# A change to a kernel

A Trainium2 kernel in raw Bass. Each change is traced through the code before it is run; then its result is given, and at the end why.

## The inputs

From the reference program:

~~~python
D_MODEL = 1024
BATCH = 1
SEQ = 256
DEPTH = 2
D_RNN = D_MODEL
RG_HEADS = 4
RG_BLOCK = D_RNN // RG_HEADS
RG_CONV_WIDTH = 4
RG_C = 8.0
D_CONV = D_MODEL
CONV_KERNEL = 31
D_FF = D_MODEL * 7 // 2
N_EXPERTS = 8
TOP_K = 2
D_FF_EXPERT = D_MODEL * 7 // 2
RMS_EPS = 1e-6
LN_EPS = 1e-5
kernel_name = "hybrid_rglru_conformer_moe_trunk"
_drawn_inputs = setup_inputs
def setup_inputs(seed: int = 0) -> dict:
    key = jax.random.key(seed)
    ks = jax.random.split(key, 32)
    f32 = jnp.float32
    n_even = (DEPTH + 1) // 2
    n_odd = DEPTH // 2
    def nrm(k, shape, fan_in):
        return jax.random.normal(k, shape, f32) * (fan_in ** -0.5)
    def small(k, shape, scale=0.02):
        return jax.random.normal(k, shape, f32) * scale
    u = jax.random.uniform(ks[11], (n_even, D_RNN), f32, minval=0.9, maxval=0.999)
    rec_lambda = jnp.log(u) - jnp.log1p(-u)
    return {
        "x": jax.random.normal(ks[0], (BATCH, SEQ, D_MODEL), f32),
        "norm_mix": 1.0 + small(ks[1], (DEPTH, D_MODEL)),
        "norm_ffn": 1.0 + small(ks[2], (DEPTH, D_MODEL)),
        "norm_out": 1.0 + small(ks[3], (D_MODEL,)),
        "rec_w_in": nrm(ks[4], (n_even, D_MODEL, 2 * D_RNN), D_MODEL),
        "rec_conv_w": nrm(ks[5], (n_even, RG_CONV_WIDTH, D_RNN), RG_CONV_WIDTH),
        "rec_conv_b": small(ks[6], (n_even, D_RNN)),
        "rec_gate_a_w": nrm(ks[7], (n_even, RG_HEADS, RG_BLOCK, RG_BLOCK), RG_BLOCK),
        "rec_gate_a_b": small(ks[8], (n_even, RG_HEADS, RG_BLOCK)),
        "rec_gate_x_w": nrm(ks[9], (n_even, RG_HEADS, RG_BLOCK, RG_BLOCK), RG_BLOCK),
        "rec_gate_x_b": small(ks[10], (n_even, RG_HEADS, RG_BLOCK)),
        "rec_lambda": rec_lambda,
        "rec_w_out": nrm(ks[12], (n_even, D_RNN, D_MODEL), D_RNN),
        "ffn_w_gate_up": nrm(ks[13], (n_even, D_MODEL, 2 * D_FF), D_MODEL),
        "ffn_w_down": nrm(ks[14], (n_even, D_FF, D_MODEL), D_FF),
        "cnv_w_pw1": nrm(ks[15], (n_odd, D_MODEL, 2 * D_CONV), D_MODEL),
        "cnv_b_pw1": small(ks[16], (n_odd, 2 * D_CONV)),
        "cnv_dw_w": nrm(ks[17], (n_odd, CONV_KERNEL, D_CONV), CONV_KERNEL),
        "cnv_dw_b": small(ks[18], (n_odd, D_CONV)),
        "cnv_ln_g": 1.0 + small(ks[19], (n_odd, D_CONV)),
        "cnv_ln_b": small(ks[20], (n_odd, D_CONV)),
        "cnv_w_pw2": nrm(ks[21], (n_odd, D_CONV, D_MODEL), D_CONV),
        "cnv_b_pw2": small(ks[22], (n_odd, D_MODEL)),
        "moe_router": nrm(ks[23], (n_odd, D_MODEL, N_EXPERTS), D_MODEL),
        "moe_w_gate_up": nrm(ks[24], (n_odd, N_EXPERTS, D_MODEL, 2 * D_FF_EXPERT), D_MODEL),
        "moe_w_down": nrm(ks[25], (n_odd, N_EXPERTS, D_FF_EXPERT, D_MODEL), D_FF_EXPERT),
    }
def setup_inputs(seed=0):
    import zlib
    import numpy as np
    out = dict(_drawn_inputs(seed))
    spreads = {}
    factors = {'norm_out': 27.07,
     'rec_gate_a_b': 8.0,
     'rec_gate_x_b': 8.0,
     'cnv_ln_b': 2.967,
     'cnv_b_pw1': 3.46,
     'cnv_dw_b': 2.718,
     'cnv_ln_g': 2.818}
    for name, (base, spread) in spreads.items():
        noise = np.random.default_rng([zlib.crc32(name.encode()), seed]).standard_normal(out[name].shape)
        drawn = base * np.exp(spread * noise) if base else spread * noise
        out[name] = __import__('jax').numpy.asarray(drawn.astype(out[name].dtype))
    for name, factor in factors.items():
        out[name] = (out[name] * factor).astype(out[name].dtype)
    return out
~~~

## The kernel

This version passes the check below. Parts that the changes do not touch are left out, as marked.

~~~python
import concourse.bass as bass
from concourse import mybir
from contextlib import ExitStack
F32 = mybir.dt.float32
F32R = mybir.dt.float32r
I32 = mybir.dt.int32
ACT = mybir.ActivationFunctionType
ALU = mybir.AluOpType
AX = mybir.AxisListType
P = 128
D = 1024
SEQ = 256
TT = SEQ // P
KT = D // P
FF = D * 7 // 2
NC = 512
NB = FF // NC
HEADS = 4
NE = 8
REC_TAPS = 4
DW_TAPS = 31
RMS_EPS = 1e-6
LN_EPS = 1e-5
RAW = 6
PARTS = 3
UNIT = 2048
BLOCK_UNITS = 6
EXPERT_UNITS = NB * BLOCK_UNITS
V_MIX, V_FFN, V_CW, V_CB, V_GA, V_GX, V_LAM = 0, 2, 4, 8, 9, 10, 11
V_PW, V_DW, V_DWB, V_LNG, V_LNB = 12, 14, 45, 46, 47
NV = 48
U_IN = 0
U_GATES = 6
U_Y1 = 8
U_OUT = 10
U_FFN = 14
U_PW1 = U_FFN + EXPERT_UNITS
U_PW2 = U_PW1 + 8
U_MOE = U_PW2 + 4
N_UNITS = U_MOE + NE * EXPERT_UNITS
TURN_BANKS = ((0, 1, 2, 3), (0, 2, 1, 3), (4, 6, 5, 7))
LAST_BANKS = (6, 0)
PE_TAPS = (14, 15)
PE_TAP_LIST = [(k, i) for k in range(KT) for i in range(PE_TAPS[k // 4])]
def build(nc, A, out):
    ctx = ExitStack()
    with ctx:
        def sem(name):
            return ctx.enter_context(nc.semaphore(name))
        def sb(name, shape, dt=F32, stack=ctx):
            return stack.enter_context(nc.sbuf_tensor(name, shape, dt))
# ... lines 52 to 66 left out
            with ExitStack() as s2:
                normed = sb("normed_a", [P, TT, D], F32, s2)
            rtmp = sb("rtmp", [P, KT, SEQ], F32, s)
            xpad = sb("xpad", [P, KT, REC_TAPS - 1 + SEQ], F32, s)
            xc = sb("xc", [P, KT, SEQ], F32, s)
            xc_hi = sb("xc_hi", [P, KT, SEQ], F32R, s)
            xc_lo = sb("xc_lo", [P, KT, SEQ], F32R, s)
            yb = sb("yb", [P, KT, SEQ], F32, s)
            rg = sb("rg", [P, KT, SEQ], F32, s)
            ig = sb("ig", [P, KT, SEQ], F32, s)
            root = sb("root", [P, KT, SEQ], F32, s)
            sp = sb("sp", [P, 8, KT], F32, s)
        with ExitStack() as s:
            normed_f = sb("normed_f", [P, TT, D], F32, s)
            sil = sb("sil", [P, TT, NC], F32, s)
            hid = sb("hid", [P, TT, NC], F32, s)
            ht_hi = sb("ht_hi", [P, TT, 4, P], F32R, s)
            ht_lo = sb("ht_lo", [P, TT, 4, P], F32R, s)
            logit_rows = sb("logit_rows", [NE, SEQ], F32, s)
            grow = sb("grow", [P, D], F32, s)
            xs_hi = sb("xs_hi", [P, TT, D], F32R, s)
            xs_lo = sb("xs_lo", [P, TT, D], F32R, s)
            xe_hi = sb("xe_hi", [P, KT, P], F32R, s)
            xe_lo = sb("xe_lo", [P, KT, P], F32R, s)
            pick = sb("pick", [P, TT, P], F32R, s)
            place_e = sb("place_e", [P, TT, P], F32R, s)
            with ExitStack() as s2:
                routed_t = sb("routed_t", [P, 4, NC], F32, s2)
            ye_hi = sb("ye_hi", [P, D], F32R, s)
            ye_lo = sb("ye_lo", [P, D], F32R, s)
            zeros = sb("zeros", [P, NC], F32R, s)
            iota = sb("iota", [P, 2 * P], F32, s)
            earlier = sb("earlier", [P, NE, NE], F32, s)
            upper = sb("upper", [P, P], F32, s)
            ones = sb("ones", [P, P], F32, s)
# ... lines 102 to 112 left out
            bias_row = sb("bias_row", [P, D], F32, s)
            sig = sb("sig", [P, 4, SEQ], F32, s)
            upad = sb("upad", [P, KT, DW_TAPS - 1 + SEQ], F32, s)
            dw = sb("dw", [P, KT, SEQ], F32, s)
            sq = sb("sq", [P, KT, SEQ], F32, s)
            act_c = sb("act_c", [P, KT, SEQ], F32, s)
            z_hi = sb("z_hi", [P, KT, SEQ], F32R, s)
            z_lo = sb("z_lo", [P, KT, SEQ], F32R, s)
            diag = sb("diag", [P, 4, P], F32, s)
            mean_w = sb("mean_w", [P, P], F32, s)
            ln_var = sb("ln_var", [P, TT], F32, s)
            ln_rstd = sb("ln_rstd", [P, TT], F32, s)
            spread = sb("spread", [P, TT, P], F32, s)
            sq_sum = sb("sq_sum", [P, 2, SEQ], F32, s)
        ps = ctx.enter_context(nc.psum_tensor("ps", [P, 8, NC], F32))
        unit_landed = [sem(f"unit_landed{i}") for i in range(RAW)]
        hi_ready, lo_ready, units_used = sem("hi_ready"), sem("lo_ready"), sem("units_used")
        x_landed, vecs_landed, late_landed, out_landed = sem("x_landed"), sem("vecs_landed"), sem("late_landed"), sem("out_landed")
        gout_landed = sem("gout_landed")
        consts = sem("consts")
        vec_t, colv_ready = sem("vec_t"), sem("colv_ready")
        squares, var_ready, rstd_ready = sem("squares"), sem("var_ready"), sem("rstd_ready")
        normed_ready, norm_t = sem("normed_ready"), sem("norm_t")
        xt_hi_ready, xt_lo_ready = sem("xt_hi_ready"), sem("xt_lo_ready")
        dve_step = sem("dve_step")
        act_step = sem("act_step")
        pool_step = sem("pool_step")
        x_out = sem("x_out")
        conv_done, xc_hi_r, xc_lo_r = sem("conv_done"), sem("xc_hi_r"), sem("xc_lo_r")
        y_out, r_out, i_out, gated = sem("y_out"), sem("r_out"), sem("i_out"), sem("gated")
        lam_exp, lam_ready, tau_ready, root_ready = sem("lam_exp"), sem("lam_ready"), sem("tau_ready"), sem("root_ready")
        decay_ready = sem("decay_ready")
        lam_neg = sem("lam_neg")
        z_ready, z_hi_r, z_lo_r = sem("z_ready"), sem("z_hi_r"), sem("z_lo_r")
        res_ready = sem("res_ready")
        f_sil, f_hid, f_t, f_hthi, f_htlo = (sem(n) for n in ("f_sil", "f_hid", "f_t", "f_hthi", "f_htlo"))
        c_sig, c_u = sem("c_sig"), sem("c_u")
# ... lines 150 to 166 left out
        def tile4(ap):
            return ap.rearrange("(k p) n -> p k n", p=P)
        def slot4(t, s):
            return t[:, s, :].rearrange("p (k n) -> p k n", k=4)
        def half(mat, kh, col):
            return tile4(mat[kh * NC:(kh + 1) * NC, col:col + NC])
# ... lines 173 to 185 left out
        def _(sp_):
            sp_.dma_start(res[:, 0, :], A["x"][0][0:P, :]).then_inc(x_landed, 16)
            sp_.dma_start(res[:, 1, :], A["x"][0][P:SEQ, :]).then_inc(x_landed, 16)
            def load(base, src, rounds=0):
                slot_n = base % RAW
                if base >= RAW:
                    sp_.wait_ge(lo_ready, base - (RAW - 1) + RAW * rounds)
                dst = raw[:, slot_n, :].rearrange("p (k n) -> p k n", k=src.shape[1])
                sp_.dma_start(dst, src).then_inc(unit_landed[slot_n], 16)
            for n, src in enumerate(rec_units):
                load(n, src)
            def ffn_gate_up(side, kh, j):
                return tile4(ffn_gu[kh * NC:(kh + 1) * NC, bass.ds(side * FF + NC * j, NC)])
            def ffn_down(j, c):
                return tile4(ffn_dn[bass.ds(NC * j, NC), c * NC:(c + 1) * NC])
# ... lines 201 to 209 left out
            def gate_up(e, j, k):
                col = (k // 2) * FF
                return moe_gu[bass.ds(e, 1), (k % 2) * NC:(k % 2 + 1) * NC, bass.ds(col + NC * j, NC)].rearrange(
                    "e (k p) n -> p (e k) n", p=P)
            def down(s, c):
                return tile4(moe_dn[bass.ds(s * NC, NC), c * NC:(c + 1) * NC])
            def expert_step(e, j, first):
                s = NB * e + j
                for k in range(BLOCK_UNITS):
                    load(first - 2 + k, gate_up(e, j, k) if k < 4 else down(s - 1, k - 4), s)
            def expert_weights(first):
                for k in range(4):
                    load(first + k, gate_up(0, 0, k))
                with sp_.Fori(1, NB) as j:
                    expert_step(0, j, first)
                with sp_.Fori(1, NE) as e:
                    with sp_.Fori(0, NB) as j:
                        expert_step(e, j, first)
                for c in range(2):
                    load(first + NE * EXPERT_UNITS - 2 + c, down(NE * NB - 1, c))
# ... lines 230 to 235 left out
            for t in range(TT):
                sp_.wait_ge(out_ready, t + 1)
                sp_.dma_start(out[0, t * P:(t + 1) * P, :], normed_f[:, t, :]).then_inc(out_landed, 16)
            sp_.wait_ge(out_landed, 16 * TT)
        @block.gpsimd
        def _(pool):
# ... lines 242 to 247 left out
            def root_of_var(n):
                pool.wait_ge(var_ready, n + 1)
                nc.gpsimd.tensor_tensor(rstd[:], var[:], mhalf[:], ALU.pow).then_inc(rstd_ready, 1)
# ... lines 251 to 276 left out
        def _(act):
            act.dma_start(vec_rows[:, :], A["vectors"]).then_inc(vecs_landed, 16)
            act.dma_start(router[:, :, :], A["moe_router"][0].rearrange("(k p) e -> p k e", p=P)).then_inc(router_landed, 16)
            steps = [0]
            def link(ins):
                steps[0] += 1
                ins.then_inc(act_step, 1)
                act.wait_ge(act_step, steps[0])
            def split_hi(base, rounds=0):
                slot_n, part = base % RAW, base % PARTS
                act.wait_ge(unit_landed[slot_n], 16 * (base // RAW + 1) + 16 * rounds)
                if base >= PARTS:
                    act.wait_ge(units_used, base - (PARTS - 1) + RAW * rounds)
                nc.scalar.activation(w_hi[:, part, :], raw[:, slot_n, :], ACT.Copy).then_inc(hi_ready, 1)
            def half_squares(c, keep):
                for t in range(TT):
                    s = slice(c * NC, (c + 1) * NC)
                    nc.scalar.activation(keep[:, t, s], res[:, t, s], ACT.Square, scale=D ** -0.5,
                                         accum_out=ss[:, c, t:t + 1]).then_inc(squares, 1)
            def norm_square(n, keep):
                for c in range(2):
                    if n:
                        act.wait_ge(res_ready, 2 * (n - 1) + c + 1)
                    elif c == 0:
                        act.wait_ge(x_landed, 32)
                    half_squares(c, keep)
            def norm_hi(n, vrow):
                act.wait_ge(colv_ready, 1)
                for k in range(KT):
                    act.wait_ge(norm_t, 4 * n + k // 2 + 1)
                    nc.scalar.activation(xt_hi[:, k, :], ps[:, TURN_BANKS[n][k // 2], (k % 2) * SEQ:(k % 2 + 1) * SEQ], ACT.Copy,
                                         scale=colv[:, k, vrow:vrow + 1]).then_inc(xt_hi_ready, 1)
# ... lines 309 to 315 left out
            def x_evac(g):
                act.wait_ge(units_used, 2 * g + 2)
                b = 4 - 4 * g
                nc.scalar.activation(xpad[:, 4 * g:4 * g + 4, REC_TAPS - 1:], ps[:, b:b + 4, 0:SEQ], ACT.Copy).then_inc(x_out, 1)
            def xc_round(g):
                act.wait_ge(conv_done, g + 1)
                nc.scalar.activation(xc_hi[:, 4 * g:4 * g + 4, :], xc[:, 4 * g:4 * g + 4, :], ACT.Copy).then_inc(xc_hi_r, 1)
            def y_evac(g, used):
                act.wait_ge(units_used, used)
                b = 4 - 4 * g
                nc.scalar.activation(yb[:, 4 * g:4 * g + 4, :], ps[:, b:b + 4, 0:SEQ], ACT.Gelu_apprx_tanh).then_inc(y_out, 1)
            def gate_evac(g, dst, bank, vrow, ready):
                for k in range(4 * g, 4 * g + 4):
                    nc.scalar.activation(dst[:, k, :], ps[:, bank + k // 2, (k % 2) * SEQ:(k % 2 + 1) * SEQ], ACT.Sigmoid,
                                         bias=colv[:, k, vrow:vrow + 1]).then_inc(ready, 1)
# ... lines 331 to 338 left out
            split_hi(8)
            act.wait_ge(units_used, U_GATES + 1)
            gate_evac(0, rg, 0, V_GA, r_out)
            gate_evac(1, rg, 0, V_GA, r_out)
            split_hi(9)
            act.wait_ge(units_used, U_GATES + 2)
            gate_evac(0, ig, 4, V_GX, i_out)
            gate_evac(1, ig, 4, V_GX, i_out)
# ... lines 347 to 370 left out
            def silu_gates(j, gate_done):
                act.wait_ge(units_used, gate_done)
                for t in range(TT):
                    nc.scalar.activation(sil[:, t, :], ps[:, 2 * t, :], ACT.Silu, scale=rstd[:, t:t + 1]).then_inc(f_sil, 1)
            def round_hidden(j):
                for t in range(TT):
                    act.wait_ge(f_t, TT * j + t + 1)
                    nc.scalar.activation(ht_hi[:, t, :, :], ps[:, 2 * t + 1, :].rearrange("p (q n) -> p q n", q=4),
                                         ACT.Copy).then_inc(f_hthi, 1)
            split_hi(U_FFN + 3)
            act.wait_ge(rstd_ready, 2)
            silu_gates(0, U_FFN + 2)
            with act.Fori(1, NB) as j:
                first = U_FFN - 2
                for k in range(3):
                    split_hi(first + k, j)
                round_hidden(j - 1)
                split_hi(first + 3, j), split_hi(first + 4, j)
                silu_gates(j, first + 2 + RAW * j)
                split_hi(first + 5, j)
            split_hi(U_PW1 - 2), split_hi(U_PW1 - 1)
            round_hidden(NB - 1)
            split_hi(U_PW1), split_hi(U_PW1 + 1)
            norm_square(2, normed_c)
            act.dma_start(bias_row[:, :], A["cnv_b_pw2"][0:1, :].broadcast_to([P, D])).then_inc(late_landed, 16)
            norm_hi(2, V_MIX + 1)
            split_hi(U_PW1 + 2), split_hi(U_PW1 + 3)
            for g in range(2):
                act.wait_ge(units_used, U_PW1 + 4 * g + 2)
                for i in range(4):
                    if g:
                        act.wait_ge(c_u, i + 1)
                    nc.scalar.activation(sig[:, i, :], ps[:, i, 0:SEQ], ACT.Sigmoid,
                                         bias=colv[:, 4 * g + i, V_PW + 1:V_PW + 2]).then_inc(c_sig, 1)
                for u in range(U_PW1 + 4 + 4 * g, U_PW1 + 8 + 2 * g):
                    split_hi(u)
            for n, (k, i) in enumerate(PE_TAP_LIST):
                if n == 4:
                    split_hi(U_PW2 + 2)
                if n >= 4:
                    act.wait_ge(diag_used, n - 3)
                nc.scalar.activation(diag[:, n % 4, :], ident[:], ACT.Copy,
                                     scale=colv[:, k, V_DW + i:V_DW + i + 1]).then_inc(diag_ready, 1)
            for g in range(2):
                s = slice(4 * g, 4 * g + 4)
                act.wait_ge(centred, g + 1)
                nc.scalar.activation(sq[:, s, :], dw[:, s, :], ACT.Square).then_inc(sq_ready, 1)
            for k in range(KT):
                act.wait_ge(ln_done, k // 2 + 1)
                nc.scalar.activation(act_c[:, k, :], sq[:, k, :], ACT.Silu, scale=colv[:, k, V_LNG:V_LNG + 1],
                                     bias=colv[:, k, V_LNB:V_LNB + 1]).then_inc(silu_c, 1)
                if k % 4 == 3:
                    g = k // 4
                    s = slice(4 * g, 4 * g + 4)
                    act.wait_ge(silu_c, k + 1)
                    nc.scalar.activation(z_hi[:, s, :], act_c[:, s, :], ACT.Copy).then_inc(cz_hi, 1)
            split_hi(U_PW2 + 3)
            split_hi(U_MOE), split_hi(U_MOE + 1)
            act.wait_ge(res_ready, 5)
            half_squares(0, normed_f)
            act.wait_ge(units_used, U_MOE)
            act.dma_start(grow[:, :], A["norm_ffn"][1:2, :].broadcast_to([P, D])).then_inc(late_landed, 16)
            for b in range(4):
                if b == 2:
                    act.wait_ge(res_ready, 6)
                    half_squares(1, normed_f)
                act.wait_ge(xr_t, b + 1)
                nc.scalar.activation(routed_t[:, b, :], ps[:, 4 + b, :], ACT.Copy).then_inc(xr_out, 1)
            act.wait_ge(xs_ready, 1)
            nc.scalar.activation(xs_hi[:, 0, :], normed_f[:, 0, :], ACT.Copy).then_inc(xs_hi_r, 1)
            act.wait_ge(logits_t, 1)
            nc.scalar.activation(logit_rows[:, :], ps[0:NE, 0, 0:SEQ], ACT.Copy).then_inc(logit_rows_r, 1)
            act.wait_ge(xs_ready, 2)
            nc.scalar.activation(xs_hi[:, 1, :], normed_f[:, 1, :], ACT.Copy).then_inc(xs_hi_r, 1)
            act.wait_ge(lmax_r, 1)
            nc.scalar.activation(gate[:, :, :], gate[:, :, :], ACT.Exp).then_inc(exp_l, 1)
            def expert_pass(p, first):
                n0, s0 = p * NE, p * NE * NB
                y0, a0 = p * (NE + 1), p * TT * (NE + 1)
                def tokens_in(n):
                    if not isinstance(n, int) or n > 0:
                        act.wait_ge(units_used, RAW * (NB * n - 1) + first + 2)
                    for h in range(2):
                        act.wait_ge(gathered, 2 * n + h + 1 + 2 * p * (NE + 1))
                        nc.scalar.activation(xe_hi[:, 4 * h:4 * h + 4, :].rearrange("p k n -> p (k n)"),
                                             ps[:, 6 + h, :], ACT.Copy).then_inc(xe_hi_r, 1)
                def silu(s, gate_done):
                    act.wait_ge(units_used, gate_done)
                    if not isinstance(s, int) or s > 0:
                        act.wait_ge(m_hid, s0 + s)
                    nc.scalar.activation(sil[:, 0, :], ps[:, 0, :], ACT.Silu).then_inc(m_sil, 1)
                def round_hidden(s):
                    act.wait_ge(m_t, s0 + 1 + s)
                    nc.scalar.activation(ht_hi[:, 0, :, :].rearrange("p q n -> p (q n)"), ps[:, 2, :],
                                         ACT.Copy).then_inc(m_hthi, 1)
                def round_output(e, used):
                    act.wait_ge(units_used, used)
                    nc.scalar.activation(ye_hi[:, :], ps[:, 4:6, :].rearrange("p b n -> p (b n)"), ACT.Copy).then_inc(ye_hi_r, 1)
                def keep_place(e, scattered_before):
                    if scattered_before is not None:
                        act.wait_ge(scattered, scattered_before)
                    act.wait_ge(pick_t, e + 1 + p * (NE + 1))
                    nc.scalar.activation(place_e[:, :, :].rearrange("p t n -> p (t n)"), ps[:, 3, 0:TT * P],
                                         ACT.Copy).then_inc(place_r, 1)
                def step(e, j, output_of_last=False, skip=0):
                    s = NB * e + j
                    for k in range(skip, 2):
                        split_hi(first - 2 + k, s)
                    if output_of_last:
                        round_output(e - 1, first - 2 + RAW * s)
                    for k in (2, 3):
                        split_hi(first - 2 + k, s)
                    silu(s, first + RAW * s)
                    round_hidden(s - 1)
                    for k in (4, 5):
                        split_hi(first - 2 + k, s)
# ... lines 487 to 508 left out
                for c in range(2):
                    act.wait_ge(units_used, last + 1 + c)
                    nc.scalar.activation(ye_hi[:, c * NC:(c + 1) * NC], ps[:, 4 + c, :], ACT.Copy).then_inc(ye_hi_r, 1)
            expert_pass(0, U_MOE)
# ... lines 513 to 516 left out
            act.wait_ge(moe_over, 1)
            act.dma_start(grow[:, :], A["norm_out"].rearrange("(o n) -> o n", o=1).broadcast_to([P, D])).then_inc(gout_landed, 16)
            half_squares(0, normed_f)
            half_squares(1, normed_f)
        @block.vector
        def _(dve):
            steps = [0]
            def link(ins):
                steps[0] += 1
                ins.then_inc(dve_step, 1)
                dve.wait_ge(dve_step, steps[0])
            def split_lo(base, rounds=0):
                slot_n, part = base % RAW, base % PARTS
                dve.wait_ge(hi_ready, base + 1 + RAW * rounds)
                nc.vector.tensor_tensor(w_lo[:, part, :], raw[:, slot_n, :], w_hi[:, part, :].bitcast(F32),
                                        ALU.subtract).then_inc(lo_ready, 1)
            def mean_square(n):
                dve.wait_ge(squares, 2 * TT * (n + 1))
                nc.vector.scalar_tensor_tensor(out=var[:], in0=ss[:, 0, :], scalar=RMS_EPS, in1=ss[:, 1, :],
                                               op0=ALU.add, op1=ALU.add).then_inc(var_ready, 1)
            def norm_scale(n, keep):
                mean_square(n)
                dve.wait_ge(rstd_ready, n + 1)
                for c in range(2):
                    s = slice(c * NC, (c + 1) * NC)
                    for t in range(TT):
                        ins = nc.vector.tensor_scalar(keep[:, t, s], res[:, t, s], rstd[:, t:t + 1], None, ALU.mult)
                    ins.then_inc(normed_ready, 1)
            def norm_lo(n, vrow):
                for k in range(KT):
                    dve.wait_ge(xt_hi_ready, KT * n + (k | 1) + 1)
                    nc.vector.scalar_tensor_tensor(
                        out=xt_lo[:, k, :], in0=ps[:, TURN_BANKS[n][k // 2], (k % 2) * SEQ:(k % 2 + 1) * SEQ],
                        scalar=colv[:, k, vrow:vrow + 1], in1=xt_hi[:, k, :].bitcast(F32),
                        op0=ALU.mult, op1=ALU.subtract).then_inc(xt_lo_ready, 1)
# ... lines 552 to 578 left out
            def xc_rest(g):
                dve.wait_ge(xc_hi_r, g + 1)
                s = slice(4 * g, 4 * g + 4)
                nc.vector.tensor_tensor(xc_lo[:, s, :], xc[:, s, :], xc_hi[:, s, :].bitcast(F32), ALU.subtract).then_inc(xc_lo_r, 1)
# ... lines 583 to 604 left out
            nc.vector.tensor_scalar(sp[:, 7, :], sp[:, 6, :], 4.0, None, ALU.mult)
            nc.vector.tensor_scalar(sp[:, 0, :], sp[:, 6, :], -8.0, None, ALU.mult).then_inc(lam_ready, 1)
            split_lo(9), split_lo(10)
            for g in range(2):
# ... lines 609 to 624 left out
            split_lo(13), split_lo(14), split_lo(15)
            def add_residual(used, bank, between=None):
                for c in range(2):
                    if c and between is not None:
                        split_lo(between)
                    dve.wait_ge(units_used, used - 1 + c)
                    for t in range(TT):
                        s = slice(c * NC, (c + 1) * NC)
                        ins = nc.vector.tensor_tensor(res[:, t, s], res[:, t, s], ps[:, bank + 2 * t + c, :], ALU.add)
                    ins.then_inc(res_ready, 1)
# ... lines 635 to 642 left out
            def hidden_block(j, up_done):
                dve.wait_ge(units_used, up_done)
                for t in range(TT):
                    dve.wait_ge(f_sil, TT * j + t + 1)
                    nc.vector.scalar_tensor_tensor(out=hid[:, t, :], in0=ps[:, 2 * t + 1, :], scalar=rstd[:, t:t + 1],
                                                   in1=sil[:, t, :], op0=ALU.mult, op1=ALU.mult).then_inc(f_hid, 1)
            def rest_hidden(j):
                for t in range(TT):
                    dve.wait_ge(f_hthi, TT * j + t + 1)
                    nc.vector.tensor_tensor(ht_lo[:, t, :, :].rearrange("p q n -> p (q n)"), ps[:, 2 * t + 1, :],
                                            ht_hi[:, t, :, :].bitcast(F32).rearrange("p q n -> p (q n)"),
                                            ALU.subtract).then_inc(f_htlo, 1)
# ... lines 655 to 673 left out
            def glu(g):
                dve.wait_ge(units_used, U_PW1 + 4 * g + 4)
                for i in range(4):
                    k = 4 * g + i
                    dve.wait_ge(c_sig, k + 1)
                    nc.vector.scalar_tensor_tensor(
                        out=upad[:, k, DW_TAPS - 1:], in0=ps[:, 4 + i, 0:SEQ],
                        scalar=colv[:, k, V_PW:V_PW + 1], in1=sig[:, i, :], op0=ALU.add, op1=ALU.mult).then_inc(c_u, 1)
            def taps(g, count):
                for tap in count:
                    for k in range(4 * g, 4 * g + 4):
                        src = upad[:, k, tap:tap + SEQ]
                        w = colv[:, k, V_DW + tap:V_DW + tap + 1]
                        if tap == DW_TAPS - 1:
                            ins = nc.vector.tensor_scalar(dw[:, k, :], src, w, colv[:, k, V_DWB:V_DWB + 1], ALU.mult, ALU.add)
                        else:
                            ins = nc.vector.scalar_tensor_tensor(out=dw[:, k, :], in0=src, scalar=w, in1=dw[:, k, :],
                                                                 op0=ALU.mult, op1=ALU.add)
                    link(ins)
            def join_taps(g):
                for k in range(4 * g, 4 * g + 4):
                    dve.wait_ge(diag_used, sum(PE_TAPS[n // 4] for n in range(k + 1)))
                    nc.vector.tensor_tensor(dw[:, k, :], dw[:, k, :], ps[:, k % 4, 0:SEQ], ALU.add).then_inc(dw_done, 1)
            mine, mine_1 = ([*range(DW_TAPS - 1, PE_TAPS[g] - 1, -1)] for g in range(2))
            glu(0)
            dve.wait_ge(consts, 5)
            dve.wait_ge(c_u, 4)
            taps(0, mine[:1])
            split_lo(U_PW1 + 6)
# ... lines 703 to 705 left out
            glu(1)
            dve.wait_ge(c_u, KT)
            for u in range(U_PW2, U_PW2 + 3):
                split_lo(u)
# ... lines 710 to 722 left out
            dve.wait_ge(var_t, 1)
            nc.vector.tensor_scalar(ln_var[:], ps[:, 5, 0:TT], LN_EPS, None, ALU.add).then_inc(lnv_ready, 1)
            dve.wait_ge(lnr_ready, 1)
            for t in range(TT):
                ins = nc.vector.tensor_scalar(spread[:, t, :], ident[:], ln_rstd[:, t:t + 1], float(D), ALU.mult, ALU.mult)
            ins.then_inc(spread_r, 1)
            dve.wait_ge(lnb_t, 1)
            for k in range(0, KT, 2):
                s = slice(k, k + 2)
                nc.vector.tensor_tensor(sq[:, s, :], dw[:, s, :], ps[:, 6:7, 0:SEQ].broadcast_to([P, 2, SEQ]),
                                        ALU.mult).then_inc(ln_done, 1)
            for g in range(2):
                s = slice(4 * g, 4 * g + 4)
                dve.wait_ge(cz_hi, g + 1)
                nc.vector.tensor_tensor(z_lo[:, s, :], act_c[:, s, :], z_hi[:, s, :].bitcast(F32), ALU.subtract).then_inc(cz_lo, 1)
            split_lo(U_PW2 + 3)
            dve.wait_ge(late_landed, 16)
            for t in range(TT):
                ins = nc.vector.tensor_tensor(res[:, t, :], res[:, t, :], bias_row[:, :], ALU.add)
            link(ins)
            split_lo(U_MOE)
            add_residual(U_MOE, 0, between=U_MOE + 1)
            mean_square(3)
            dve.wait_ge(rstd_ready, 4)
            dve.wait_ge(late_landed, 32)
            for t in range(TT):
                nc.vector.scalar_tensor_tensor(out=normed_f[:, t, :], in0=res[:, t, :], scalar=rstd[:, t:t + 1],
                                               in1=grow[:, :], op0=ALU.mult, op1=ALU.mult).then_inc(xs_ready, 1)
            def rest_tokens(t):
                dve.wait_ge(xs_hi_r, t + 1)
                nc.vector.tensor_tensor(xs_lo[:, t, :], normed_f[:, t, :], xs_hi[:, t, :].bitcast(F32), ALU.subtract).then_inc(xs_lo_r, 1)
            rest_tokens(0)
            dve.wait_ge(consts, 9)
            dve.wait_ge(logits_t, 2)
            for t in range(TT):
                ins = nc.vector.tensor_scalar(logit[:, t, :], ps[:, 1, t * NE:(t + 1) * NE], rstd[:, t:t + 1], None, ALU.mult)
            link(ins)
            for t in range(TT):
                other = logit[:, t:t + 1, :].broadcast_to([P, NE, NE])
                own = logit[:, t, :].unsqueeze(2).broadcast_to([P, NE, NE])
# ... lines 763 to 771 left out
            link(nc.vector.tensor_reduce(rank[:, :, :].rearrange("p t e -> p (t e)"),
                                         cmp_gt[:, :, :, :].rearrange("p t a b -> p (t a) b"), AX.X, ALU.add))
            nc.vector.tensor_scalar(chosen[:, :, :], rank[:, :, :], 1.5, None, ALU.is_lt).then_inc(ranked, 1)
            link(nc.vector.tensor_reduce(small[:, 0:TT], logit[:, :, :], AX.X, ALU.max))
            nc.vector.tensor_tensor(gate[:, :, :], logit[:, :, :], small[:, 0:TT].unsqueeze(2).broadcast_to([P, TT, NE]),
# ... lines 777 to 783 left out
            def softmax():
                dve.wait_ge(exp_l, 1)
                dve.wait_ge(ranked, 1)
                link(nc.vector.tensor_tensor(gate[:, :, :], gate[:, :, :], chosen[:, :, :], ALU.mult))
                link(nc.vector.tensor_reduce(small[:, 2:2 + TT], gate[:, :, :], AX.X, ALU.add))
                link(nc.vector.reciprocal(small[:, 4:4 + TT], small[:, 2:2 + TT]))
                link(nc.vector.tensor_tensor(gate[:, :, :], gate[:, :, :],
                                             small[:, 4:4 + TT].unsqueeze(2).broadcast_to([P, TT, NE]), ALU.mult))
                link(nc.vector.tensor_reduce(small[:, 6:7], ps[:, 2, 0:NE], AX.X, ALU.max))
                nc.vector.tensor_copy(most[:, :], small[:, 6:7]).then_inc(most_r, 1)
            def expert_pass(p, first):
                n0, s0 = p * NE, p * NE * NB
                y0, a0 = p * (NE + 1), p * TT * (NE + 1)
                def make_pick(n):
                    if not isinstance(n, int) or n > 0:
                        dve.wait_ge(pick_t, n + p * (NE + 1))
                    for t in range(TT):
                        ins = nc.vector.tensor_scalar(pick[:, t, :], iota[:, p * P:(p + 1) * P],
                                                      slot[:, t, bass.ds(n, 1)], None, ALU.is_equal)
                    ins.then_inc(pick_r, 1)
                def tokens_in(n, between=None):
                    for h in range(2):
                        if h and between is not None:
                            split_lo(between)
                        dve.wait_ge(xe_hi_r, 2 * n + h + 1 + 2 * p * (NE + 1))
                        nc.vector.tensor_tensor(xe_lo[:, 4 * h:4 * h + 4, :].rearrange("p k n -> p (k n)"), ps[:, 6 + h, :],
                                                xe_hi[:, 4 * h:4 * h + 4, :].bitcast(F32).rearrange("p k n -> p (k n)"),
                                                ALU.subtract).then_inc(xe_lo_r, 1)
                def hidden(s, up_done):
                    dve.wait_ge(m_sil, s0 + 1 + s)
                    dve.wait_ge(units_used, up_done)
                    nc.vector.tensor_tensor(hid[:, 0, :], sil[:, 0, :], ps[:, 1, :], ALU.mult).then_inc(m_hid, 1)
                def rest_hidden(s):
                    dve.wait_ge(m_hthi, s0 + 1 + s)
                    nc.vector.tensor_tensor(ht_lo[:, 0, :, :].rearrange("p q n -> p (q n)"), ps[:, 2, :],
                                            ht_hi[:, 0, :, :].bitcast(F32).rearrange("p q n -> p (q n)"),
                                            ALU.subtract).then_inc(m_htlo, 1)
                def rest_output(e):
                    dve.wait_ge(ye_hi_r, y0 + 1 + e)
                    nc.vector.tensor_tensor(ye_lo[:, :], ps[:, 4:6, :].rearrange("p b n -> p (b n)"), ye_hi[:, :].bitcast(F32),
                                            ALU.subtract).then_inc(ye_lo_r, 1)
                def add_output(e, t):
                    dve.wait_ge(scattered, a0 + TT * e + t + 1)
                    nc.vector.scalar_tensor_tensor(
                        out=res[:, t, :], in0=ps[:, 6:8, :].rearrange("p b n -> p (b n)"),
                        scalar=gate[:, t, bass.ds(e, 1)], in1=res[:, t, :], op0=ALU.mult, op1=ALU.add).then_inc(added, 1)
# ... lines 830 to 833 left out
                    if output_of_last:
                        rest_output(e - 1)
                    split_lo(first, s)
                    if output_of_last:
                        add_output(e - 1, 0)
                    split_lo(first + 1, s)
                    rest_hidden(s - 1)
                    for k in (4, 5):
                        split_lo(first - 2 + k, s)
                    hidden(s, first + 2 + RAW * s)
                    if output_of_last:
                        add_output(e - 1, 1)
                make_pick(0)
                if p == 0:
                    softmax()
                for k in range(0 if p else 2, 2):
                    split_lo(first + k)
                tokens_in(0, between=first + 2)
                for k in range(3, 6):
                    split_lo(first + k)
                hidden(0, first + 4)
                step(0, 1, skip=2)
                make_pick(1)
                with dve.Fori(2, NB) as j:
                    step(0, j)
                tokens_in(1)
                with dve.Fori(1, NE) as e:
                    step(e, 0)
                    step(e, 1, output_of_last=True)
                    make_pick(e + 1)
                    with dve.Fori(2, NB) as j:
                        step(e, j)
                    tokens_in(e + 1)
# ... lines 867 to 888 left out
            dve.wait_ge(rstd_ready, 5)
            dve.wait_ge(gout_landed, 16)
            for t in range(TT):
                nc.vector.scalar_tensor_tensor(out=normed_f[:, t, :], in0=res[:, t, :], scalar=rstd[:, t:t + 1],
                                               in1=grow[:, :], op0=ALU.mult, op1=ALU.mult).then_inc(out_ready, 1)
        @block.tensor
        def _(pe):
            def passes(dst, stat, mov, start, stop, loose=False):
                (sh, sl), (mh, ml) = stat, mov
                nc.tensor.matmul(dst, sh, ml, start=start, stop=False, skip_group_check=loose)
                nc.tensor.matmul(dst, sl, mh, start=False, stop=False, skip_group_check=loose)
                return nc.tensor.matmul(dst, sh, mh, start=False, stop=stop, skip_group_check=loose)
            def turn_tokens(src, ready, count, banks, done):
                for k in range(KT):
                    if k % 4 == 0:
                        pe.wait_ge(ready, count + k // 4 + 1)
                    for t in range(TT):
                        c = (k % 2) * SEQ + t * P
                        ins = nc.tensor.transpose(ps[:, banks[k // 2], c:c + P], src[:, t, k * P:(k + 1) * P], ident[:])
                    if k % 2:
                        ins.then_inc(done, 1)
            def channel_major(u0, banks, xt, fresh=None):
                for kh in range(2):
                    if fresh is not None:
# ... lines 913 to 916 left out
                    for nt in range(4):
                        for k in range(4):
                            c = slice(k * NC + nt * P, k * NC + nt * P + P)
                            ins = passes(ps[:, banks + nt, 0:SEQ], (w_hi[:, q, c], w_lo[:, q, c]),
                                         (xt[0][:, 4 * kh + k, :], xt[1][:, 4 * kh + k, :]),
                                         start=(kh == 0 and k == 0), stop=(kh == 1 and k == 3))
                    ins.then_inc(units_used, 1)
            def token_major(u0, zt, bank, ready):
                for kh in range(2):
                    pe.wait_ge(ready, kh + 1)
                    for c in range(2):
# ... lines 928 to 930 left out
                        for t in range(TT):
                            for k in range(4):
                                s = slice(t * P, (t + 1) * P)
                                ins = passes(ps[:, bank + 2 * t + c, :], (zt[0][:, 4 * kh + k, s], zt[1][:, 4 * kh + k, s]),
                                             (w_hi[:, q, k * NC:(k + 1) * NC], w_lo[:, q, k * NC:(k + 1) * NC]),
                                             start=(kh == 0 and k == 0), stop=(kh == 1 and k == 3))
                        ins.then_inc(units_used, 1)
            def keep_clock(count, bank):
                for _ in range(count):
                    nc.tensor.matmul(ps[:, bank, :], xt_hi[:, 0, 0:P], xt_hi[:, 0:2, :].rearrange("p k n -> p (k n)"),
                                     start=True, stop=True)
            pe.wait_ge(consts, 1)
            pe.wait_ge(vecs_landed, 16)
            for k in range(KT):
                ins = nc.tensor.transpose(ps[:, 7, k * NV:(k + 1) * NV], vec_rows[:, k * P:(k + 1) * P], ident[0:NV, 0:NV])
# ... lines 946 to 957 left out
            for gate_n in range(2):
# ... lines 959 to 963 left out
                for h in range(HEADS):
                    for jt in range(2):
                        for k in range(2):
                            c = slice((2 * h + k) * 2 * P + jt * P, (2 * h + k) * 2 * P + jt * P + P)
                            ins = passes(ps[:, 4 * gate_n + h, jt * SEQ:(jt + 1) * SEQ],
                                         (w_hi[:, q, c], w_lo[:, q, c]),
                                         (xc_hi[:, 2 * h + k, :], xc_lo[:, 2 * h + k, :]), start=(k == 0), stop=(k == 1))
                ins.then_inc(units_used, 1)
            pe.wait_ge(r_out, KT)
            channel_major(U_Y1, 0, xt)
# ... lines 974 to 978 left out
            def hidden_transpose(dst, src):
                for q in range(4):
                    ins = nc.tensor.transpose(dst[:, q * P:(q + 1) * P], src[:, q * P:(q + 1) * P], ident[:])
                return ins
            def project(dst, xt_k, q, k, start, stop, loose):
                return passes(dst, xt_k, (w_hi[:, q, k * NC:(k + 1) * NC], w_lo[:, q, k * NC:(k + 1) * NC]), start, stop, loose)
            def ffn_project(side, base, rounds=0, fresh=False):
                for kh in range(2):
# ... lines 987 to 989 left out
                    for t in range(TT):
                        s = slice(t * P, (t + 1) * P)
                        for k in range(4):
                            kk = 4 * kh + k
                            ins = project(ps[:, 2 * t + side, :], (xt_hi[:, kk, s], xt_lo[:, kk, s]), (base + kh) % PARTS, k,
                                          start=(kk == 0), stop=(kk == KT - 1), loose=False)
                    ins.then_inc(units_used, 1)
                    if side == 0 and kh == 0 and not fresh:
                        ffn_turn(rounds - 1)
            def ffn_turn(j):
                for t in range(TT):
                    pe.wait_ge(f_hid, TT * j + t + 1)
                    hidden_transpose(ps[:, 2 * t + 1, :], hid[:, t, :]).then_inc(f_t, 1)
            def ffn_down(j, base, rounds=0, first=False):
                for c in range(2):
                    pe.wait_ge(lo_ready, base + c + 1 + RAW * rounds)
                    for t in range(TT):
                        if c == 0:
                            pe.wait_ge(f_htlo, TT * j + t + 1)
                        for k in range(4):
                            ins = project(ps[:, 4 + 2 * t + c, :], (ht_hi[:, t, k, :], ht_lo[:, t, k, :]), (base + c) % PARTS, k,
                                          start=(first and k == 0), stop=False, loose=True)
                    ins.then_inc(units_used, 1)
            def ffn_step(j, first=False):
                pe.wait_ge(f_sil, TT * j)
                ffn_project(0, U_FFN - 2, j)
                ffn_down(j - 1, U_FFN, j, first)
                ffn_project(1, U_FFN + 2, j)
# ... lines 1018 to 1086 left out
                def weights(base, rounds=0):
                    pe.wait_ge(lo_ready, base + 1 + RAW * rounds)
                    return base % PARTS
                def gate_or_up(bank, base, rounds=0, tokens=None):
                    for kh in range(2):
                        if tokens is not None:
                            pe.wait_ge(xe_lo_r, tokens + kh)
                        q = weights(base + kh, rounds)
                        for k in range(4):
                            kk = 4 * kh + k
                            ins = project(ps[:, bank, :], (xe_hi[:, kk, :], xe_lo[:, kk, :]), q, k,
                                          start=(kk == 0), stop=(kk == KT - 1), loose=False)
                        ins.then_inc(units_used, 1)
                def turn(s):
                    pe.wait_ge(m_hid, s0 + 1 + s)
                    hidden_transpose(ps[:, 2, :], hid[:, 0, :]).then_inc(m_t, 1)
                def down(s, base, rounds=0):
                    pe.wait_ge(m_htlo, s0 + 1 + s)
                    for c in range(2):
                        q = weights(base + c, rounds)
                        for k in range(4):
                            ins = project(ps[:, 4 + c, :], (ht_hi[:, 0, k, :], ht_lo[:, 0, k, :]), q, k,
                                          start=False, stop=False, loose=True)
                        ins.then_inc(units_used, 1)
# ... lines 1111 to 1123 left out
                def scatter_half(t, c, bank):
                    for part, y in enumerate((ye_hi, ye_lo)):
                        ins = nc.tensor.matmul(ps[:, bank + c, :], place_e[:, t, :], y[:, c * NC:(c + 1) * NC],
                                               start=(part == 0), stop=(part == 1))
                    return ins
                def scatter(t):
                    scatter_half(t, 0, 6)
                    scatter_half(t, 1, 6).then_inc(scattered, 1)
                def open_output():
                    for c in range(2):
                        nc.tensor.matmul(ps[:, 4 + c, :], zeros[:, 0:P], zeros[:, :], start=True, stop=False,
                                         skip_group_check=True)
# ... lines 1136 to 1186 left out
_VECTORS = ["norm_mix", "norm_ffn", "rec_conv_w", "rec_conv_b", "rec_gate_a_b", "rec_gate_x_b", "rec_lambda",
            "cnv_b_pw1", "cnv_dw_w", "cnv_dw_b", "cnv_ln_g", "cnv_ln_b"]
_INS = ["x", "norm_ffn", "norm_out", "rec_w_in", "rec_gate_a_w", "rec_gate_x_w", "rec_w_out", "ffn_w_gate_up",
        "ffn_w_down", "cnv_w_pw1", "cnv_w_pw2", "cnv_b_pw2", "moe_router", "moe_w_gate_up", "moe_w_down"]
def kernel(**inputs):
# ... lines 1192 to 1198 left out
    for name, a in laid.items():
        a = np.ascontiguousarray(a)
        arrays[f"in_{name}"] = a
        aps[name] = nc.dram_tensor(f"in_{name}", a.shape, F32, kind="ExternalInput").ap()
    out = nc.dram_tensor("out", (1, SEQ, D), F32, kind="ExternalOutput").ap()
# ... lines 1204 to 1207 left out
~~~

## The check

Each version is built for the chip and then run in the instruction-level simulator with its race detector on. The run must end, and the outputs must be finite and agree with the reference within bounds. A version can fail by a data race, a semaphore race, a deadlock, NaN or inf, wrong values, a read of memory that it has not written, or a refusal by the build. The simulator fills memory that was never written with NaN and refuses most reads of bytes that still belong to an earlier tile. The race detector takes semaphore waits and drains, with what follows from them, as order. Queue order serves between TensorE's matmuls and transposes, except in the row-tile case below; on another engine it does not order a compute instruction's write after an earlier compute instruction's read, whatever the distance. It also counts as data races, when nothing orders them, two engines on one PSUM bank and 32-partition quadrant, reads included; two matmuls from different row tiles of one tiling mode into one bank and quadrant; and two Pool instructions in which different Q7 cores both read or both write the same 16 partitions, the cores being counted from each operand's start partition. A wait on an engine's compute instruction covers its earlier compute instructions. Most reads of SBUF or PSUM bytes last written under another tensor's name are refused, padding included.

## Change 1, to the kernel above

~~~diff
--- before.py
+++ after.py
@@ -79,11 +79,11 @@
         with ExitStack() as s:
             normed_f = sb("normed_f", [P, TT, D], F32, s)
             sil = sb("sil", [P, TT, NC], F32, s)
+            grow = sb("grow", [P, D], F32, s)
             hid = sb("hid", [P, TT, NC], F32, s)
             ht_hi = sb("ht_hi", [P, TT, 4, P], F32R, s)
             ht_lo = sb("ht_lo", [P, TT, 4, P], F32R, s)
             logit_rows = sb("logit_rows", [NE, SEQ], F32, s)
-            grow = sb("grow", [P, D], F32, s)
             xs_hi = sb("xs_hi", [P, TT, D], F32R, s)
             xs_lo = sb("xs_lo", [P, TT, D], F32R, s)
             xe_hi = sb("xe_hi", [P, KT, P], F32R, s)
@@ -127,8 +127,8 @@
         ps = ctx.enter_context(nc.psum_tensor("ps", [P, 8, NC], F32))
         unit_landed = [sem(f"unit_landed{i}") for i in range(RAW)]
         hi_ready, lo_ready, units_used = sem("hi_ready"), sem("lo_ready"), sem("units_used")
-        x_landed, vecs_landed, late_landed, out_landed = sem("x_landed"), sem("vecs_landed"), sem("late_landed"), sem("out_landed")
-        gout_landed = sem("gout_landed")
+        x_landed, vecs_landed, bias_landed, out_landed = sem("x_landed"), sem("vecs_landed"), sem("bias_landed"), sem("out_landed")
+        grow_landed, gout_landed = sem("grow_landed"), sem("gout_landed")
         consts = sem("consts")
         vec_t, colv_ready = sem("vec_t"), sem("colv_ready")
         squares, var_ready, rstd_ready = sem("squares"), sem("var_ready"), sem("rstd_ready")
@@ -392,7 +392,7 @@
             round_hidden(NB - 1)
             split_hi(U_PW1), split_hi(U_PW1 + 1)
             norm_square(2, normed_c)
-            act.dma_start(bias_row[:, :], A["cnv_b_pw2"][0:1, :].broadcast_to([P, D])).then_inc(late_landed, 16)
+            act.dma_start(bias_row[:, :], A["cnv_b_pw2"][0:1, :].broadcast_to([P, D])).then_inc(bias_landed, 16)
             norm_hi(2, V_MIX + 1)
             split_hi(U_PW1 + 2), split_hi(U_PW1 + 3)
             for g in range(2):
@@ -411,6 +411,8 @@
                     act.wait_ge(diag_used, n - 3)
                 nc.scalar.activation(diag[:, n % 4, :], ident[:], ACT.Copy,
                                      scale=colv[:, k, V_DW + i:V_DW + i + 1]).then_inc(diag_ready, 1)
+            act.wait_ge(c_u, KT)
+            act.dma_start(grow[:, :], A["norm_ffn"][1:2, :].broadcast_to([P, D])).then_inc(grow_landed, 16)
             for g in range(2):
                 s = slice(4 * g, 4 * g + 4)
                 act.wait_ge(centred, g + 1)
@@ -428,8 +430,6 @@
             split_hi(U_MOE), split_hi(U_MOE + 1)
             act.wait_ge(res_ready, 5)
             half_squares(0, normed_f)
-            act.wait_ge(units_used, U_MOE)
-            act.dma_start(grow[:, :], A["norm_ffn"][1:2, :].broadcast_to([P, D])).then_inc(late_landed, 16)
             for b in range(4):
                 if b == 2:
                     act.wait_ge(res_ready, 6)
@@ -736,7 +736,7 @@
                 dve.wait_ge(cz_hi, g + 1)
                 nc.vector.tensor_tensor(z_lo[:, s, :], act_c[:, s, :], z_hi[:, s, :].bitcast(F32), ALU.subtract).then_inc(cz_lo, 1)
             split_lo(U_PW2 + 3)
-            dve.wait_ge(late_landed, 16)
+            dve.wait_ge(bias_landed, 16)
             for t in range(TT):
                 ins = nc.vector.tensor_tensor(res[:, t, :], res[:, t, :], bias_row[:, :], ALU.add)
             link(ins)
@@ -744,7 +744,7 @@
             add_residual(U_MOE, 0, between=U_MOE + 1)
             mean_square(3)
             dve.wait_ge(rstd_ready, 4)
-            dve.wait_ge(late_landed, 32)
+            dve.wait_ge(grow_landed, 16)
             for t in range(TT):
                 nc.vector.scalar_tensor_tensor(out=normed_f[:, t, :], in0=res[:, t, :], scalar=rstd[:, t:t + 1],
                                                in1=grow[:, :], op0=ALU.mult, op1=ALU.mult).then_inc(xs_ready, 1)
@@ -801,10 +801,8 @@
                         ins = nc.vector.tensor_scalar(pick[:, t, :], iota[:, p * P:(p + 1) * P],
                                                       slot[:, t, bass.ds(n, 1)], None, ALU.is_equal)
                     ins.then_inc(pick_r, 1)
-                def tokens_in(n, between=None):
+                def tokens_in(n):
                     for h in range(2):
-                        if h and between is not None:
-                            split_lo(between)
                         dve.wait_ge(xe_hi_r, 2 * n + h + 1 + 2 * p * (NE + 1))
                         nc.vector.tensor_tensor(xe_lo[:, 4 * h:4 * h + 4, :].rearrange("p k n -> p (k n)"), ps[:, 6 + h, :],
                                                 xe_hi[:, 4 * h:4 * h + 4, :].bitcast(F32).rearrange("p k n -> p (k n)"),
@@ -846,9 +844,9 @@
                 make_pick(0)
                 if p == 0:
                     softmax()
-                for k in range(0 if p else 2, 2):
+                for k in range(0 if p else 2, PARTS):
                     split_lo(first + k)
-                tokens_in(0, between=first + 2)
+                tokens_in(0)
                 for k in range(3, 6):
                     split_lo(first + k)
                 hidden(0, first + 4)
~~~

### Trace

1. Hunks in order.
   - Allocation: `grow` moves from after `logit_rows` to between `sil` and `hid`. This shifts `hid`, `ht_hi`, `ht_lo` and `logit_rows` up by 4096 bytes; total size is unchanged.
   - Semaphores: `late_landed` is split into `bias_landed` and `grow_landed`, one more semaphore.
   - ACT: the `bias_row` DMA increments `bias_landed`.
   - ACT: the `grow` DMA moves up behind the diag loop, under `act.wait_ge(c_u, KT)`.
   - ACT: the old DMA and its `act.wait_ge(units_used, U_MOE)` are removed.
   - DVE: two waits are renamed, and the second value goes from 32 to 16.
   - DVE: `tokens_in` loses `between`; `split_lo(first + 2)` now runs before `tokens_in(0)`.

2. Offsets from the scope's base, in bytes per partition. `normed_f` is 0..8192 and `sil` 8192..12288. New: `grow` 12288..16384, `hid` 16384..20480, `ht_hi` 20480..24576, `ht_lo` 24576..28672, `logit_rows` 28672..29696. Old: `hid` 12288, `ht_hi` 16384, `ht_lo` 20480, `logit_rows` 24576..25600, `grow` 25600..29696. `xs_hi` starts at 29696 both times, so everything later stays put.

3. The conv scope's first lines are left out. `normed_c` is 8192 bytes if shaped like `normed_a`, and the `bias_row` DMA is issued before normed_c is scaled and turned, so the two should not share bytes. With `normed_c` first: `bias_row` 8192..12288, `sig` 4×256×4 = 4096 bytes at 12288..16384, `upad` 8×286×4 = 9152 bytes at 16384..25536, `dw` 25536..33728, `sq` to 41920, `act_c` to 50112, `z_hi` to 58304, `z_lo` to 66496. Under that reading the new `grow` covers exactly `sig`. The first lines of the scope cannot be confirmed from the print.

4. Is `sig` dead when the early DMA is issued? `sig` is written by ACT (`c_sig`) and read only in `glu`, each read ending in `.then_inc(c_u, 1)`. Two calls of four give 8 = `KT`, so `act.wait_ge(c_u, KT)` needs all of them. Every glu read waited on `c_sig`, so the ACT writes to `sig` are ordered before the DMA too. The wait closes both the write-after-read and the write-after-write.

5. Can the new `c_u` wait hang? `PE_TAP_LIST` has 4×14 + 4×15 = 116 entries. The last trip, n = 115, already waits `diag_used` ≥ 112, which includes tap products for k = 7, whose `upad` row is written by glu's eighth increment. `glu(1)` itself needs `c_sig` 8, given by ACT before the diag loop, and PW1 units whose splits ACT has also issued by then. No cycle is introduced.

6. Does anything write 12288..16384 between the DMA and its reader? Candidates are neighbours: `sil` ends at 12288, and `hid` starts at 16384 and is next written in MoE. `half_squares(0, normed_f)` stays in 0..8192. DVE waits `grow_landed` ≥ 16, the full increment of that semaphore's single DMA, before reading `grow`. The later `norm_out` load uses `gout_landed` and still stands behind `moe_over`. On this range nothing intervenes.

7. Shifted buffers in the FFN phase. `hid` is written by DVE after `units_used`, and the FFN runs downstream of the recurrent residual, so recurrent tensors at the new bytes are finished. Conv then reuses the bytes: `glu` writes `upad` after PW1 units. PE read `hid` in `ffn_turn` and `ht_hi`/`ht_lo` in `ffn_down` earlier in its queue, and PE matmuls complete in program order. `dw` over `ht_lo`'s 25536..28672 is written later still, by `taps`.

8. The pad columns of `upad` are prepared in left-out lines, presumably on Pool under `consts`. Formerly they lay on `ht_hi` and `ht_lo` (k = 4..7 on `ht_lo`), whose last reader is the final FFN down. A guard good for that also covers `hid`, read earlier by PE. The guard's own line is not printed.

9. Shifted buffers in MoE. `hid`, `ht_hi` and the start of `ht_lo` cover `upad`: DVE taps end in `link`, and the PE tap products precede PW2. `ht_lo` and `logit_rows` touch `dw`. DVE's last `dw` reads carry `ln_done`, ACT waits for all four (`k // 2 + 1`), and DVE later waits `cz_hi`. ACT's Square reads carry `sq_ready`, and the chain through variance to `ln_done` comes back to ACT before `logit_rows` is written. `logit_rows` is written whole before its transposes read it. No name is read before its own write here.

10. What leaned on the removed `units_used` ≥ `U_MOE`? `routed_t` lies after `place_e` at 56320..64512, on `z_hi` and `z_lo`, which PW2 reads. ACT writes `routed_t[:, b]` only after `xr_t` ≥ b + 1. Those PE instructions turn `res`, so they come after `token_major`, and a wait on one covers earlier PE instructions. `normed_f` was written before the removed wait already. `half_squares(1, ...)` waits `res_ready` 6, itself behind `units_used` ≥ `U_MOE`. `xs_hi` waits `xs_ready`, downstream of that.

11. Semaphore sharing: with the DMA moved early and one shared count, `wait 16` could have mixed two loads. The Trainium skill's DMA page warns that two DMAs in flight on one semaphore can satisfy a wait early. Separate `bias_landed` and `grow_landed` remove that. No printed line still names `late_landed`.

12. `split_lo(first + 2)` before `tokens_in(0)`: could it block? It waits `hi_ready` ≥ first + 3. ACT's `split_hi(first + 2)` waits `units_used` ≥ first, meaning only units before the pass. The load of that unit waits `lo_ready` ≥ first − 3. Neither needs `xe_lo`. ACT may run its `tokens_in(0)` first, but that waits only on `gathered`. A cycle would need the second gather half behind a projection waiting on `xe_lo_r`; PE's order and ACT's are partly left out, and nothing printed shows it.

13. For p = 0 the loop now runs k = 2, and for p = 1 k = 0, 1, 2; the next loop starts at 3. Split order and total `lo_ready` increments are unchanged, so loader and PE counts hold. The `w_lo` part (first + 2) % 3 is free by the same `units_used` ≥ first, reached through `hi_ready`. `tokens_in(1)` and `tokens_in(e + 1)` never passed `between`.

14. Weighing. The riskiest new access is the early DMA into `grow` on `sig`'s bytes, closed by `act.wait_ge(c_u, KT)`. Remaining doubt lies in the unprinted head of the conv scope and the hidden gather order. The forecast is that the version should pass.

Verdict before the run: it passes the check (chance of passing: 88 in 100).

### Result

The version passed the check.

## Why change 1 passed

A near version failed with a semaphore race:

~~~text
SemaphoreRace: DVE (I-2277) waits for semaphore $111 late_landed >= 16, which can be met by Activation (I-774) (incremented it to 16) and also by Activation (I-1062) (incremented it to 32): on hardware the wait may pass after either.
~~~

From that version to this one:

~~~diff
--- before.py
+++ after.py
@@ -128,6 +128,6 @@
         unit_landed = [sem(f"unit_landed{i}") for i in range(RAW)]
         hi_ready, lo_ready, units_used = sem("hi_ready"), sem("lo_ready"), sem("units_used")
-        x_landed, vecs_landed, late_landed, out_landed = sem("x_landed"), sem("vecs_landed"), sem("late_landed"), sem("out_landed")
-        gout_landed = sem("gout_landed")
+        x_landed, vecs_landed, bias_landed, out_landed = sem("x_landed"), sem("vecs_landed"), sem("bias_landed"), sem("out_landed")
+        grow_landed, gout_landed = sem("grow_landed"), sem("gout_landed")
         consts = sem("consts")
         vec_t, colv_ready = sem("vec_t"), sem("colv_ready")
@@ -393,5 +393,5 @@
             split_hi(U_PW1), split_hi(U_PW1 + 1)
             norm_square(2, normed_c)
-            act.dma_start(bias_row[:, :], A["cnv_b_pw2"][0:1, :].broadcast_to([P, D])).then_inc(late_landed, 16)
+            act.dma_start(bias_row[:, :], A["cnv_b_pw2"][0:1, :].broadcast_to([P, D])).then_inc(bias_landed, 16)
             norm_hi(2, V_MIX + 1)
             split_hi(U_PW1 + 2), split_hi(U_PW1 + 3)
@@ -413,5 +413,5 @@
                                      scale=colv[:, k, V_DW + i:V_DW + i + 1]).then_inc(diag_ready, 1)
             act.wait_ge(c_u, KT)
-            act.dma_start(grow[:, :], A["norm_ffn"][1:2, :].broadcast_to([P, D])).then_inc(late_landed, 16)
+            act.dma_start(grow[:, :], A["norm_ffn"][1:2, :].broadcast_to([P, D])).then_inc(grow_landed, 16)
             for g in range(2):
                 s = slice(4 * g, 4 * g + 4)
@@ -737,5 +737,5 @@
                 nc.vector.tensor_tensor(z_lo[:, s, :], act_c[:, s, :], z_hi[:, s, :].bitcast(F32), ALU.subtract).then_inc(cz_lo, 1)
             split_lo(U_PW2 + 3)
-            dve.wait_ge(late_landed, 16)
+            dve.wait_ge(bias_landed, 16)
             for t in range(TT):
                 ins = nc.vector.tensor_tensor(res[:, t, :], res[:, t, :], bias_row[:, :], ALU.add)
@@ -745,5 +745,5 @@
             mean_square(3)
             dve.wait_ge(rstd_ready, 4)
-            dve.wait_ge(late_landed, 32)
+            dve.wait_ge(grow_landed, 16)
             for t in range(TT):
                 nc.vector.scalar_tensor_tensor(out=normed_f[:, t, :], in0=res[:, t, :], scalar=rstd[:, t:t + 1],
~~~

The place where it could most easily have broken is the early load of `grow`. It can now be in flight together with the `bias_row` load, since no printed wait on the Activation queue makes the first land before the second is issued. In the near version both carried `.then_inc(late_landed, 16)`, and DVE's `dve.wait_ge(late_landed, 16)` stood for the bias alone. The message names that wait and the two Activation increments that can meet it. Here `bias_landed` and `grow_landed` each have one DMA, so each wait for 16 means the full count of its own load. The message states the rule; the DMA page supports it: two in-flight DMAs on one semaphore can fill the count early, hence one semaphore per slot.

In the kernel before the change one shared semaphore was safe because the second DMA followed `act.wait_ge(res_ready, 5)`. The fifth `res_ready` increment comes from `add_residual(U_MOE, 0, between=U_MOE + 1)`, which DVE runs only after it has passed `dve.wait_ge(late_landed, 16)`. The second load was therefore not issued until that wait was over; the change moves the load ahead of this edge.

The early write itself is kept off `sig`'s readers by `act.wait_ge(c_u, KT)`, if `grow` lies on `sig`; the case without it was not run.

On a chip. No chip run of this version is shown, and a pass in the simulator leaves that open.

The trace in hindsight. The forecast was right. Step 11 decided it: separate semaphores remove the mixed count, which is exactly the near version's race. Step 4 closes the reuse of `sig` with the `c_u` wait, eight increments for `KT` = 8. Step 8's "k = 4..7 on `ht_lo`" holds under step 3's layout: with rows of 1144 bytes from 16384, the pads of k = 4..7 run from 20960 to 24512, inside old `ht_lo` at 20480..24576. Steps 3, 8 and 12 rested on left-out lines: the conv scope's head, the pad guard and the gather order. The pass settles for the simulator that none of these doubts produced a fault.

To carry over. When a DMA is issued earlier, check whether it shares a completion semaphore with another load that may still be in flight; an intermediate wait on the shared count then no longer identifies the first load.
